# A change to a kernel

A Trainium2 kernel in raw Bass. Each change is traced through the code before it is run; then its result is given, and at the end why.

## The inputs

From the reference program:

~~~python
D_MODEL = 1024
BATCH = 1
SEQ = 256
DEPTH = 2
N_A_LAYERS = DEPTH // 2
N_B_LAYERS = DEPTH - N_A_LAYERS
A_HEADS = 8
A_HEAD_DIM = 128
A_WIDTH = A_HEADS * A_HEAD_DIM
A_CONV = 4
A_CHUNK = 64
B_HEADS = 16
B_GROUPS = 2
B_HPG = B_HEADS // B_GROUPS
B_HEAD_DIM = 64
B_WIDTH = B_HEADS * B_HEAD_DIM
N_BRANCH = 3
L_CMP = 32
CMP_STRIDE = 16
CMP_HIDDEN = 256
L_SLC = 64
N_SEL = 16
WINDOW = 512
Q_BLOCK = 64
NUM_BUCKETS = 32
MAX_DISTANCE = 128
EPS = 1e-6
NEG_INF = -1e30
SEL_BOOST = 1e9
CHUNK = 64
N_MIXERS = 2
N_SB_LAYERS = (DEPTH + 1) // 2
N_RG_LAYERS = DEPTH // 2
SB_HEADS = 16
SB_HEAD_DIM = D_MODEL // SB_HEADS
Q_BLOCK_2 = 128
RG_WIDTH = D_MODEL
RG_BLOCKS = 16
RG_BLOCK_DIM = RG_WIDTH // RG_BLOCKS
RG_CONV = 4
RG_C = 8.0
D_FF = 4 * D_MODEL
_drawn_inputs = setup_inputs
def setup_inputs(seed=0):
    out = dict(first_inputs(seed))
    for name, value in second_inputs(seed + 1).items():
        if name != "x":
            out[name + "_2"] = value
    return out
def setup_inputs(seed=0):
    import zlib
    import numpy as np
    out = dict(_drawn_inputs(seed))
    spreads = {}
    factors = {'rel_bias': 4.528,
     'ada_b': 2.994,
     'norm_g': 6.985,
     'a_onorm_g': 8.0,
     'kv_norm_g': 8.0,
     'cmp_pos_k': 8.0,
     'cmp_pos_v': 8.0,
     'cmp_k_w1': 4.197,
     'cmp_k_w2': 4.169,
     'norm_mix_2': 5.027,
     'norm_mlp_2': 3.659,
     'rg_conv_b_2': 5.342,
     'rg_b_a_2': 64.0,
     'rg_b_x_2': 49.05,
     'norm_final_2': 7.561}
    for name, (base, spread) in spreads.items():
        noise = np.random.default_rng([zlib.crc32(name.encode()), seed]).standard_normal(out[name].shape)
        drawn = base * np.exp(spread * noise) if base else spread * noise
        out[name] = __import__('jax').numpy.asarray(drawn.astype(out[name].dtype))
    for name, factor in factors.items():
        out[name] = (out[name] * factor).astype(out[name].dtype)
    return out
~~~

## The kernel

This version passes the check below. Parts that the changes do not touch are left out, as marked.

~~~python
from contextlib import ExitStack
import numpy as np
import concourse.bass as bass
from concourse import mybir
F32 = mybir.dt.float32
F32R = mybir.dt.float32r
BF16 = mybir.dt.bfloat16
ALU = mybir.AluOpType
ACT = mybir.ActivationFunctionType
AX = mybir.AxisListType.X
P = 128
T = 256
MT = T // P
D = 1024
KC = D // P
# ... lines 16 to 21 stand in the diff
BH, BG, HD = 16, 2, 64
BUCKETS, MAX_DIST = 32, 128
HOT_ROWS = 3 * BUCKETS + 1
L_CMP, CMP_STRIDE = 32, 16
NCMP = (T - L_CMP) // CMP_STRIDE + 1
CMP_HID = 256
DFF = 4 * D
FFG = 512
NFFG = DFF // FFG
RAW_SLOTS, SPLIT_SLOTS = 3, 2
BLK = 2048
# ... lines 33 to 39 stand in the diff
PARAM = {}
_at = 0
for _name, _n in (("c", KC), ("ada_shift0", KC), ("ada_scale0", KC), ("ada_shift1", KC), ("ada_scale1", KC),
                  ("norm_g0", KC), ("norm_g1", KC), ("kv_g", KC), ("a_conv", CONV * 24), ("onorm", 1),
                  ("A_log", AH), ("dt_bias", AH), ("mix0", KC), ("mix1", KC), ("mlp0", KC), ("mlp1", KC),
                  ("rg_conv", CONV * KC), ("rg_conv_b", KC), ("rg_ba", KC), ("rg_bx", KC), ("lam", KC),
# ... lines 46 to 49 left out
def make_consts():
# ... lines 51 to 53 left out
    def put(name, v):
        at, n = CONST[name]
        c[:, at:at + n] = v
    put("ident", a == b)
    put("cum", a <= b)
    put("ones", 1.0)
    put("neg_incl", np.where(b >= a, 0.0, NEG))
    put("neg_strict", np.where(b > a, 0.0, NEG))
    levels = [((a // (2 * s) == b // (2 * s)) & (a % (2 * s) >= s) & (b % (2 * s) < s)) for s in (2, 4, 8, 16, 32, 64)]
    put("level", np.concatenate(levels, axis=1))
    put("level1T", (a // 2 == b // 2) & (b % 2 == 1) & (a % 2 == 0))
    put("suffix", np.where(a >= b, -1.0, 0.0))
# ... lines 66 to 71 stand in the diff
    nf = np.maximum(n, 1).astype(np.float32)
    large = exact + (np.log(nf / np.float32(exact)) / np.float32(np.log(MAX_DIST / exact))
                     * (BUCKETS - exact)).astype(np.int32)
    bucket = np.where(n < exact, n, np.minimum(large, BUCKETS - 1))
    hot = np.zeros((HOT_ROWS, 2 * T - 1), mybir.dt.np(BF16))
    for piece in range(3):
# ... lines 78 to 83 left out
def weight_blocks(I):
    out = []
    def rows(name, w, cols, k0, nk, kind="mm"):
        src = w.rearrange("(c p) n -> p c n", p=P)[:, k0:k0 + nk, cols]
        out.append((kind, name, src, nk, src.shape[2]))
    def ada(layer, n):
        for half in range(2):
            rows(f"ada{layer}", I["ada_w"][layer], slice(n * 512, (n + 1) * 512), 4 * half, 4, "ada")
# ... lines 92 to 94 left out
    def feature_major(name, w, c0, n=256):
        rows(name, w, slice(c0, c0 + n), 0, KC)
# ... lines 97 to 102 left out
    for n in range(2):
        token_major("a_z", a_in, slice(3 * AW + n * 512, 3 * AW + (n + 1) * 512))
        ada(0, 4 + n)
    for n in range(2):
        token_major("a_out", I["a_out_w"][0], slice(n * 512, (n + 1) * 512))
# ... lines 108 to 110 left out
    for w in ("cmp_k_w1", "cmp_v_w1"):
        for half in range(2):
            rows(w, I[w], slice(0, CMP_HID), 8 * half, 8)
# ... lines 114 to 119 left out
    for n in range(6):
        token_major("b_z", b_in, slice(D + n * 512, D + (n + 1) * 512))
        if n in (1, 3):
            ada(1, 4 + n // 2)
    for n in range(2):
        token_major("b_out", I["b_out_w"][0], slice(n * 512, (n + 1) * 512))
# ... lines 126 to 128 left out
    for n in range(2):
        token_major("sb_v", qkv, slice(2 * D + n * 512, 2 * D + (n + 1) * 512))
    for n in range(2):
        token_major("sb_o", I["sb_w_o_2"][0], slice(n * 512, (n + 1) * 512))
    def mlp(layer):
        up = I["mlp_w1_2"][layer]
        down = I["mlp_w2_2"][layer].rearrange("(c p) n -> p c n", p=P)
        for g in range(NFFG + 1):
            if g < NFFG:
                for n in range(2):
                    feature_major(f"up{layer}", up, g * FFG + n * 256)
            if g >= 1:
                for n in range(2):
# ... lines 142 to 148 stand in the diff
    mlp(1)
    return out
class Chain:
    def __init__(self, eng, sem):
        self.eng, self.sem, self.n = eng, sem, 0
    def mark(self, ins):
        ins.then_inc(self.sem, 1)
        self.n += 1
    def settle(self):
        self.eng.wait_ge(self.sem, self.n)
    def link(self, ins):
        self.mark(ins)
        self.settle()
def build(nc, I, O, stop=99):
# ... lines 163 to 167 left out
    first_mm, last_mm = {}, {}
    for m, b in enumerate(mm_raw):
        first_mm.setdefault(blocks[b][1], m)
        last_mm[blocks[b][1]] = m
    with ExitStack() as ctx:
# ... lines 173 to 181 left out
        S = Semaphores()
        G = [ctx.enter_context(nc.psum_tensor(f"G{i}", [P, 512], F32)) for i in range(4)]
        TB = [ctx.enter_context(nc.psum_tensor(f"T{i}", [P, 512], F32)) for i in range(2)]
        X = [ctx.enter_context(nc.psum_tensor(f"X{i}", [P, 512], F32)) for i in range(2)]
# ... lines 186 to 200 left out
        def const(name):
            at, n = CONST[name]
            return consts[:, at:at + n]
# ... lines 204 to 207 left out
        one_col, eps_col = ones[:, 0:1], const("eps")
# ... lines 209 to 286 left out
        with ExitStack() as second:
# ... lines 288 to 302 left out
            with ExitStack() as rg_stage:
# ... lines 304 to 306 left out
                gT = rsb("gT", [P, KC, T])
                xp2 = [rsb(f"xp2{i}", [P, 2, T + CONV - 1]) for i in range(2)]
                xc = rsb("xc", [P, KC, T])
                rr = rsb("rr", [P, KC, T])
                ii = rsb("ii", [P, KC, T])
                th = rsb("th", [P, KC, T])
                den = rsb("den", [P, KC, T])
                sl = rsb("sl", [P, KC])
                sl8 = rsb("sl8", [P, KC])
                nsl8 = rsb("nsl8", [P, KC])
# ... lines 317 to 335 left out
        def _(sp):
            sp.dma_start(params[:, :], I["params"]).then_inc(S["params_in"], 16)
            for b, (kind, _, src, nk, n) in enumerate(blocks):
# ... lines 339 to 345 left out
                sp.dma_start(slot_view(raw[s], b), src).then_inc(S[f"raw_in{s}"], 16)
# ... lines 347 to 352 left out
        def _(pool):
# ... lines 354 to 368 left out
            for i in range(2):
                pool.memset(wbd[i][:, :, :], 0.0).then_inc(S["wbd_zero"], 1)
            pool.wait_ge(S["wbd_zero"], 2)
            for i, w in enumerate(("rg_w_a_2", "rg_w_x_2")):
                src = I[w][0].rearrange("(c two) i j -> two i c j", two=2)
# ... lines 374 to 379 stand in the diff
            n = {"fm": 0, "tm": 0}
            def split_hi(m):
                if m >= len(mm_raw):
                    return
                b = mm_raw[m]
# ... lines 385 to 389 left out
                nc.scalar.activation(w_hi[s][:, 0:nk * w], raw[b % RAW_SLOTS][:, 0:nk * w], ACT.Copy).then_inc(S["w_hi"], 1)
            def log_exp_tables():
                act.preload_act_table_set("natural_log_exp_and_others")
            def norm_stats(r):
# ... lines 394 to 396 left out
                for i, (m, half) in enumerate(HALVES_FIRST if r in (1, 2, 4, 6) else TILES_FIRST):
                    if r > 0:
                        act.wait_ge(S["x_ready"], XR[r] - 3 + i)
                    cs = slice(half * 512, (half + 1) * 512)
                    ch.link(nc.scalar.activation(xn[:, m, cs], xres[:, m, cs], ACT.Square, accum_out=ss[:, half, m:m + 1]))
                    if half == 0:
                        ch.mark(nc.scalar.activation(ss_half[:, m:m + 1], ss[:, 0, m:m + 1], ACT.Identity, scale=1.0 / D,
                                                     bias=eps_col))
                    else:
                        ch.link(nc.scalar.activation(lnss[:, m:m + 1], ss[:, 1, m:m + 1], ACT.Ln, scale=1.0 / D,
                                                     bias=ss_half[:, m:m + 1]))
                        nc.scalar.activation(rstd[:, m:m + 1], lnss[:, m:m + 1], ACT.Exp, scale=-0.5).then_inc(S["rstd"], 1)
            def transposed_hi(call, scale=None, shifted=None, after=None):
                if after is not None:
                    act.wait_ge(S["w_used"], last_mm[after] + 1)
                if shifted is not None:
                    act.wait_ge(S["mod"], shifted + 1)
                for g in range(4):
                    bank = TR_BANK[g]
                    act.wait_ge(S["tr_done"], 4 * TR[call] + g + 1)
                    if scale is None and shifted is None:
                        ins = nc.scalar.activation(hT_hi[:, 2 * g:2 * g + 2, :], bank[:, :].rearrange("p (c t) -> p c t", c=2),
                                                   ACT.Copy)
                    else:
                        for c in range(2):
                            k = 2 * g + c
                            src = bank[:, c * T:(c + 1) * T]
                            if shifted is None:
                                ins = nc.scalar.activation(hT_hi[:, k, :], src, ACT.Copy, scale=scale(k))
                            else:
                                ins = nc.scalar.activation(hT_hi[:, k, :], src, ACT.Identity,
                                                           scale=mod_scale[shifted][:, k:k + 1],
                                                           bias=mod_shift[shifted][:, k:k + 1])
# ... lines 430 to 436 left out
            for g in range(8):
                act.wait_ge(S["toep_done"], g + 1)
                nc.scalar.activation(toep[:, :, g * 32:(g + 1) * 32],
                                     G[g % 4][:, :].rearrange("p (j h) -> p h j", h=BH), ACT.Copy).then_inc(S["toep_out"], 1)
            act.wait_ge(S["toep_done"], 9)
            nc.scalar.activation(bias_cmp[:, :, :, :].rearrange("p q h n -> p q n h"),
                                 TB[0][:, 0:MT * NCMP * BH].rearrange("p (q n h) -> p q n h", q=MT, h=BH),
                                 ACT.Copy).then_inc(S["toep_out"], 1)
# ... lines 445 to 451 left out
            nc.scalar.activation(bal[:, :, :], bal[:, :, :], ACT.Ln, bias=one_col).then_inc(S["ba_ln"], 1)
            nc.scalar.activation(expA[:, :], param("A_log"), ACT.Exp).then_inc(S["ba_ln"], 1)
            act.wait_ge(S["ba_sp"], 1)
            nc.scalar.activation(beta[:, :, :], basp[:, :, 0:8], ACT.Exp, scale=-1.0).then_inc(S["beta"], 1)
            def conv_silu(f):
                act.wait_ge(S["conv"], f + 1)
# ... lines 458 to 460 left out
            for f in range(12):
                m = first_mm["a_qkv"] + f
                act.wait_ge(S["w_used"], m + 1)
                if f >= 2:
                    act.wait_ge(S["conv"], f - 1)
                nc.scalar.activation(xpad[f % 2][:, :, CONV - 1:T + CONV - 1], X[f % 2][:, :].rearrange("p (c t) -> p c t", c=2),
                                     ACT.Copy).then_inc(S["fm_out"], 1)
# ... lines 468 to 486 left out
            nc.scalar.activation(lnn[:, :, :, :].rearrange("p a m h -> p (a m h)"), X[0][:, 0:32], ACT.Ln,
                                 bias=eps_col).then_inc(S["lnn"], 1)
            act.wait_ge(S["lnn"], 1)
            nc.scalar.activation(rq[:, :, :], lnn[:, 0, :, :], ACT.Exp, scale=-0.5).then_inc(S["rq"], 1)
            nc.scalar.activation(eg[:, :, :], gcs[:, 0:2, :], ACT.Exp).then_inc(S["rq"], 1)
            act.wait_ge(S["ge"], 2)
            nc.scalar.activation(kf[:, :, :], ge[:, :, :], ACT.Exp).then_inc(S["rq"], 1)
            act.wait_ge(S["ge"], 3)
            nc.scalar.activation(kdec[:, :], kdec[:, :], ACT.Exp).then_inc(S["rq"], 1)
            for hg in range(2):
                for m in range(MT):
                    act.wait_ge(S["dec_arg"], 2 * (2 * hg + m) + 2)
                    nc.scalar.activation(at_[m][:, :, :], at_[m][:, :, :], ACT.Exp).then_inc(S["dec"], 1)
                    nc.scalar.activation(mt_[m][:, :, :], mt_[m][:, :, :], ACT.Exp).then_inc(S["dec"], 1)
                for m in range(MT):
                    act.wait_ge(S["d1T"], 2 * hg + m + 1)
                    nc.scalar.activation(dd[m][:, :, :], quad(X[m]), ACT.Copy).then_inc(S["d1"], 1)
                act.wait_ge(S["u0"], hg + 1)
                nc.scalar.activation(uu[:, :, :], quad(G[0]), ACT.Copy).then_inc(S["u0_sb"], 1)
                act.wait_ge(S["s1"], hg + 1)
                nc.scalar.activation(s1[:, :, :], quad(G[2]), ACT.Copy).then_inc(S["s1_sb"], 1)
                act.wait_ge(S["v1"], hg + 1)
                nc.scalar.activation(vn[:, :, :], quad(TB[0]), ACT.Copy).then_inc(S["v1_sb"], 1)
            act.wait_ge(S["o_sq"], 1)
            ch.link(nc.scalar.activation(onn[:, :], onn[:, :], ACT.Ln, scale=1.0 / 128, bias=eps_col))
            nc.scalar.activation(onn[:, :], onn[:, :], ACT.Exp, scale=-0.5).then_inc(S["o_rstd"], 1)
# ... lines 513 to 515 left out
            def split_for(m):
                split_hi(m + 2)
# ... lines 518 to 523 left out
            f0 = 12
            act.wait_ge(S["w_used"], m0 + 1)
            for i in range(2):
                for g in range(BG):
                    src = X[0][g * HD:(g + 1) * HD, i * T:(i + 1) * T]
# ... lines 529 to 532 left out
            ins.then_inc(S["fm_out"], 1)
            split_for(m0)
            for br in range(2):
# ... lines 536 to 541 left out
                nc.scalar.activation(vtok[br][:, :, :], bank[:, T:2 * T].rearrange("p (m n) -> p m n", m=MT),
                                     ACT.Copy).then_inc(S["fm_out"], 1)
                split_for(m0 + 1 + br)
            for i, w in enumerate(("cmp_k_w1", "cmp_v_w1")):
                act.wait_ge(S["win"], i + 1)
                nc.scalar.activation(win_hi[i][:, :, :], win[i][:, :, :, :].rearrange("p c g n -> p c (g n)"),
                                     ACT.Copy).then_inc(S["win_hi"], 1)
# ... lines 549 to 565 left out
            nc.scalar.activation(vc[:, :, :], TB[1][0:NCMP, 0:BG * HD].rearrange("p (g d) -> p g d", g=BG),
                                 ACT.Copy).then_inc(S["cmp_v"], 1)
# ... lines 568 to 574 left out
            f0 = 15
            for f in range(4):
                m = first_mm["b_q"] + f
                act.wait_ge(S["w_used"], m + 1)
                nc.scalar.activation(qB[:, 2 * f:2 * f + 2, :], X[(f0 + f) % 2][:, :].rearrange("p (c t) -> p c t", c=2),
                                     ACT.Copy, scale=HD ** -0.5).then_inc(S["fm_out"], 1)
# ... lines 581 to 593 left out
            nc.scalar.activation(pc[:, :, :, :], pc[:, :, :, :], ACT.Exp).then_inc(S["c_exp"], 1)
            act.wait_ge(S["c_tr"], 1)
            nc.scalar.activation(pcT, TB[0][0:8 * NCMP, :], ACT.Copy).then_inc(S["c_trs"], 1)
            for h in range(BH + 1):
                if h < BH:
                    act.wait_ge(S["nmx"], h + 1)
                    for br in range(2):
                        for q in range(MT):
                            i = 2 * br + q
                            sl_ = slice(0, P) if q == 0 else slice(P, 3 * P)
                            ins = nc.scalar.activation(pr[h % 2][:, br, sl_], pr[h % 2][:, br, sl_], ACT.Exp,
                                                       bias=nmx[:, h % 2, i:i + 1], accum_out=esum[:, h, br, q:q + 1])
# ... lines 606 to 608 left out
                if h >= 1:
# ... lines 610 to 612 left out
                    nc.scalar.activation(pT[(h - 1) % 2][:, 0, :], TB[0][:, 0:384], ACT.Copy).then_inc(S["pT0"], 1)
# ... lines 614 to 622 left out
            f0 = 19
            for f in range(8):
# ... lines 625 to 627 left out
                nc.scalar.activation(dst, X[(f0 + f) % 2][:, :].rearrange("p (c t) -> p c t", c=2), ACT.Copy,
                                     scale=HD ** -0.5 if f < 4 else 1.0).then_inc(S["fm_out"], 1)
# ... lines 630 to 641 left out
            for h in range(BH + 2):
                if h < BH:
                    act.wait_ge(S["z_min"], h + 1)
                    ch.link(nc.scalar.activation(es[h % 2][:, :, :], es[h % 2][:, :, :], ACT.Exp))
                    nc.scalar.activation(es[h % 2][:, :, :], es[h % 2][:, :, :], ACT.Ln, bias=one_col).then_inc(S["z_ln"], 1)
                if 1 <= h <= BH:
# ... lines 648 to 651 left out
                    nc.scalar.activation(ws[g % 2][:, :, :], G[g % 4][:, 0:384].rearrange("p (c n) -> p c n", c=3),
                                         ACT.Exp).then_inc(S["w_exp"], 1)
            transposed_hi("o2", after="sb_v")
            for m in range(first_mm["sb_o"], last_mm["sb_o"]):
# ... lines 656 to 658 left out
            def mlp_act(layer, norm, f0):
                norm_stats(norm)
                split_for(last_mm[("sb_o", "rg_o")[layer]])
                transposed_hi(f"m{layer}", scale=lambda k: param(f"mlp{layer}")[:, k:k + 1],
                              after=("sb_o", "rg_o")[layer])
                mu = first_mm[f"up{layer}"]
                for g in range(NFFG + 1):
                    if g < NFFG:
                        m = mu if g == 0 else mu + 2 + 4 * (g - 1)
                        for n_ in range(2):
# ... lines 669 to 672 left out
                            nc.scalar.activation(ur[b % 2][:, :, :], X[(f0 + b) % 2][:, :].rearrange("p (c t) -> p c t", c=2),
                                                 ACT.Relu).then_inc(S["fm_out"], 1)
                            split_for(m + n_)
                            act.wait_ge(S["fm_out"], f0 + b + 1)
# ... lines 677 to 686 left out
            if stop <= 4:
                return
            norm_stats(5)
            split_for(last_mm["down0"])
            act.wait_ge(S["lam_min"], 1)
            ch.link(nc.scalar.activation(sl8[:, :], sl[:, :], ACT.Exp))
# ... lines 693 to 710 stand in the diff
                        ins = nc.scalar.activation(dst[:, k, :], bank[:, (k % 2) * T:(k % 2 + 1) * T], ACT.Sigmoid,
                                                   bias=param(b)[:, k:k + 1])
# ... lines 713 to 735 stand in the diff
                nc.scalar.activation(hT_hi[:, sl2, :], xc[:, sl2, :], ACT.Copy).then_inc(S["rg_hi"], 1)
            for m in range(first_mm["rg_o"], last_mm["rg_o"]):
                split_for(m)
            if stop <= 5:
                return
# ... lines 741 to 743 left out
        def _(dve):
            ch = Chain(dve, S["dve_own"])
            a_next = [0]
            def split_lo(m):
# ... lines 748 to 755 left out
                nc.vector.tensor_tensor(w_lo[s][:, 0:nk * w], raw[b % RAW_SLOTS][:, 0:nk * w],
                                        w_hi[s][:, 0:nk * w].bitcast(F32), ALU.subtract).then_inc(S["w_split"], 1)
# ... lines 758 to 785 left out
            def modulation(layer):
# ... lines 787 to 790 left out
                nc.vector.scalar_tensor_tensor(mod_scale[layer][:, :], mod_tmp[:, :], 1.0, param(f"norm_g{layer}"),
                                               ALU.add, ALU.mult).then_inc(S["mod"], 1)
# ... lines 793 to 808 left out
            def shifted_lo(call, layer):
                for g in range(4):
                    dve.wait_ge(S["hT_hi"], 4 * TR[call] + g + 1)
# ... lines 812 to 820 left out
            for i in range(2):
                nc.vector.memset(xpad[i][:, :, 0:CONV - 1], 0.0).then_inc(S["xpad_zero"], 1)
# ... lines 823 to 843 left out
            dve.wait_ge(S["w_used"], first_mm["a_ba"] + 1)
# ... lines 845 to 859 left out
            for f in range(12):
                m = first_mm["a_qkv"] + f
                split_lo(m + 2)
                dve.wait_ge(S["fm_out"], f + 1)
                if f >= 2:
                    dve.wait_ge(S["conv_silu"], f - 1)
                for k in range(CONV):
                    for c in range(2):
                        acc = cacc[f % 2][:, c, :]
                        src = xpad[f % 2][:, c, k:k + T]
# ... lines 870 to 878 left out
                ins.then_inc(S["conv"], 1)
# ... lines 880 to 890 left out
            nc.vector.scalar_tensor_tensor(cj[:, :, :], lnk, 0.5, gcs[:, 0:2, :], ALU.mult, ALU.add).then_inc(S["ge"], 1)
            ch.link(nc.vector.scalar_tensor_tensor(ge[:, :, :], lnk, -0.5, gcs[:, 0:2, :], ALU.mult, ALU.add))
            nc.vector.tensor_tensor(ge[:, :, :], ge[:, :, :], basp[:, :, 0:8], ALU.subtract).then_inc(S["ge"], 1)
            dve.wait_ge(S["ge"], 2)
            nc.vector.tensor_tensor(kdec[:, :], gcs[:, 2, :], cj[:, 0, :], ALU.subtract).then_inc(S["ge"], 1)
# ... lines 896 to 900 left out
            for hg in range(2):
# ... lines 902 to 922 left out
                for m in range(MT):
                    dve.wait_ge(S["mt"], 2 * hg + m + 1)
                    ch.link(nc.vector.tensor_tensor(ddT[m][:, :, :], mt_[m][:, :, :], four(const("level1T")), ALU.mult))
                    nc.vector.tensor_tensor(ddT[m][:, :, :], four(ident), ddT[m][:, :, :], ALU.subtract).then_inc(S["d1T_sb"], 1)
# ... lines 927 to 952 left out
                nc.vector.tensor_tensor(r1[:, :, :], vb[1][:, :, :], r1[:, :, :], ALU.subtract).then_inc(S["r1"], 1)
# ... lines 954 to 962 left out
            nc.vector.tensor_reduce(onn[:, :], x16, AX, ALU.add).then_inc(S["o_sq"], 1)
# ... lines 964 to 971 left out
            def gate_row(layer):
                dve.wait_ge(S["gate_rows"], layer + 1)
                for i in range(2):
                    nc.vector.tensor_tensor(gate_bc[layer][:, i * 512:(i + 1) * 512], X[i][:, :],
                                            gate_bc[layer][:, i * 512:(i + 1) * 512], ALU.add).then_inc(S["gate_sb"], 1)
            def split_for(m):
                split_lo(m + 2)
            def residual(n, stage, pair, gate=None):
                cs = slice(n * 512, (n + 1) * 512)
                for m in range(MT):
                    if m == 0:
                        dve.wait_ge(S["tile0"], pair + 1)
                    else:
                        dve.wait_ge(S["w_used"], first_mm[stage] + 2 * n + 2)
# ... lines 986 to 989 left out
                    nc.vector.tensor_tensor(xres[:, m, cs], xres[:, m, cs], added, ALU.add).then_inc(S["x_ready"], 1)
# ... lines 991 to 1005 left out
            dve.wait_ge(S["fm_out"], 13)
            for i, w in enumerate(("pos_k", "pos_v")):
                for g in range(BG):
                    base = tok2[i][:, g, :]
                    for c in range(0, 16, 8):
                        src = base[:, 2 * c:2 * c + 16 * NCMP].rearrange("p (n x) -> p x n", x=16)[:, 0:16:2, :]
# ... lines 1012 to 1020 left out
            for i in range(2):
                dve.wait_ge(S["win_hi"], i + 1)
                nc.vector.tensor_tensor(win_lo[i][:, :, :], win[i][:, :, :, :].rearrange("p c g n -> p c (g n)"),
                                        win_hi[i][:, :, :].bitcast(F32), ALU.subtract).then_inc(S["win_lo"], 1)
# ... lines 1025 to 1049 left out
            for q in range(MT):
                for odd in range(2):
                    src = TB[odd][:, q * 8 * NCMP:(q + 1) * 8 * NCMP].rearrange("p (h n) -> p h n", h=8)
# ... lines 1053 to 1056 left out
            nc.vector.tensor_tensor(pc[:, :, :, :].rearrange("p q h n -> p (q h) n"),
                                    pc[:, :, :, :].rearrange("p q h n -> p (q h) n"),
                                    cmx[:, :, :].rearrange("p q h -> p (q h)").unsqueeze(2).to_broadcast([P, MT * BH, NCMP]),
                                    ALU.subtract).then_inc(S["c_arg"], 1)
# ... lines 1061 to 1076 left out
            def gated_heads(h2):
                dve.wait_ge(S["o_head"], 2 * h2 + 2)
                for q in range(MT):
                    src = X[h2 % 2][:, :].rearrange("p (h b q d) -> p q b h d", h=2, b=2, q=MT)[:, q]
# ... lines 1081 to 1121 left out
            for q in range(MT):
                nc.vector.tensor_tensor(xn[:, q, :], xn[:, q, :], sz[:, q, 2, :], ALU.add).then_inc(S["xn_ready"], 1)
# ... lines 1124 to 1150 left out
            def sb_out(g):
                dve.wait_ge(S["sb_pv"], 4 * g + 4)
                for q in range(MT):
                    src = X[g % 2][:, :].rearrange("p (h q d) -> p q h d", h=4, q=MT)[:, q]
# ... lines 1155 to 1169 left out
            def mlp_dve(layer, norm):
# ... lines 1171 to 1173 left out
                f0 = 27 + 24 * layer
                mu = first_mm[f"up{layer}"]
                for g in range(NFFG + 1):
                    if g < NFFG:
                        m = mu if g == 0 else mu + 2 + 4 * (g - 1)
                        for n_ in range(2):
# ... lines 1180 to 1182 left out
                            dve.wait_ge(S["fm_out"], f0 + b + 1)
                            ch.link(nc.vector.tensor_tensor(usq[b % 2][:, :, :], ur[b % 2][:, :, :], ur[b % 2][:, :, :],
                                                            ALU.mult))
                            dve.wait_ge(S["u_hi"], u + 1)
                            nc.vector.tensor_tensor(uT_lo[g % 2][:, 2 * n_:2 * n_ + 2, :], usq[b % 2][:, :, :],
                                                    uT_hi[g % 2][:, 2 * n_:2 * n_ + 2, :].bitcast(F32), ALU.subtract)\
# ... lines 1189 to 1194 left out
                for m in range(MT):
# ... lines 1196 to 1199 left out
                    for n_ in range(2):
                        cs = slice(n_ * 512, (n_ + 1) * 512)
                        nc.vector.tensor_tensor(xres[:, m, cs], xres[:, m, cs], G[2 * m + n_][:, :], ALU.add)\
# ... lines 1203 to 1206 left out
            for i in range(2):
                nc.vector.memset(xp2[i][:, :, 0:CONV - 1], 0.0).then_inc(S["xp2_zero"], 1)
            ch.mark(nc.vector.tensor_scalar(nsl8[:, :], param("lam"), -1.0, None, ALU.mult))
            ch.settle()
            nc.vector.tensor_scalar(sl[:, :], nsl8[:, :], 30.0, None, ALU.min).then_inc(S["lam_min"], 1)
            norm_apply(5)
            dve.wait_ge(S["lam_ln"], 1)
            ch.link(nc.vector.tensor_tensor(sl[:, :], nsl8[:, :], sl8[:, :], ALU.max))
            nc.vector.tensor_scalar(sl8[:, :], sl[:, :], 8.0, None, ALU.mult).then_inc(S["lam8"], 1)
            nc.vector.tensor_scalar(nsl8[:, :], sl[:, :], -8.0, None, ALU.mult).then_inc(S["lam8"], 1)
            transposed_lo("rg", scale=lambda k: param("mix1")[:, k:k + 1])
            split_for(last_mm["down0"])
# ... lines 1219 to 1232 stand in the diff
                            ins = nc.vector.tensor_scalar(acc, src, wconv[:, k, kc:kc + 1], param("rg_conv_b")[:, kc:kc + 1],
                                                          ALU.mult, ALU.add)
                        else:
                            ins = nc.vector.scalar_tensor_tensor(acc, src, wconv[:, k, kc:kc + 1], acc, ALU.mult, ALU.add)
                        if (k, c) != (CONV - 1, 1):
                            ch.mark(ins)
# ... lines 1239 to 1260 stand in the diff
                sl2 = slice(2 * c, 2 * c + 2)
                dve.wait_ge(S["rg_hi"], c + 1)
                nc.vector.tensor_tensor(hT_lo[:, sl2, :], xc[:, sl2, :], hT_hi[:, sl2, :].bitcast(F32), ALU.subtract)\
                    .then_inc(S["rg_lo"], 1)
            project("rg_o", 16)
# ... lines 1266 to 1274 left out
        def _(pe):
# ... lines 1276 to 1286 left out
                n["mm"] += 1
                pe.wait_ge(S["w_split"], m + 1)
                s, b = m % SPLIT_SLOTS, mm_raw[m]
                return m, slot_view(w_hi[s], b), slot_view(w_lo[s], b)
            def hT(k, m=None):
# ... lines 1292 to 1298 stand in the diff
                for c in range(2):
                    for k in range(KC):
                        if c == 0:
                            fresh(call, k)
                        cs = slice(c * P, (c + 1) * P)
                        ins = passes(bank[:, c * T:(c + 1) * T], (hi[:, k, cs], lo[:, k, cs]), hT(k), k == 0, k == KC - 1)
                ins.then_inc(S["w_used"], 1)
            def token_blocks(banks, call=None):
                for half in range(2):
                    _, hi, lo = take()
                    for m in range(MT):
                        for c in range(4):
                            k = 4 * half + c
                            if m == 0:
                                fresh(call, k)
                            ins = passes(banks[m][:, :], hT(k, m), (hi[:, c, :], lo[:, c, :]), k == 0, k == KC - 1)
                        if (half, m) == (1, 0):
                            ins.then_inc(S["tile0"], 1)
                    ins.then_inc(S["w_used"], 1)
            def transposes(call):
                for m in range(MT):
                    pe.wait_ge(S["xn_ready"], XN[call] - 1 + m)
# ... lines 1321 to 1360 left out
            for f in range(12):
                if f >= 2:
                    pe.wait_ge(S["fm_out"], f - 1)
# ... lines 1364 to 1371 left out
            pe.wait_ge(S["fm_out"], 12)
# ... lines 1373 to 1476 left out
            for br in range(2):
                bank = X[(1 + br) % 2]
                if br == 1:
                    pe.wait_ge(S["fm_out"], 13)
# ... lines 1481 to 1515 left out
            pe.wait_ge(S["fm_out"], 15)
# ... lines 1517 to 1527 left out
            for f in range(4):
                if f >= 2:
                    pe.wait_ge(S["fm_out"], 15 + f - 1)
# ... lines 1531 to 1537 left out
            pe.wait_ge(S["fm_out"], 19)
# ... lines 1539 to 1612 left out
            for f in range(8):
                if f >= 2:
                    pe.wait_ge(S["fm_out"], 19 + f - 1)
# ... lines 1616 to 1618 left out
            pe.wait_ge(S["fm_out"], 27)
# ... lines 1620 to 1659 left out
            for b in range(2):
                token_blocks(G[2 * b:2 * b + 2], "o2" if b == 0 else None)
            if stop <= 3:
                return
            def mlp_pe(layer):
                transposes(f"m{layer}")
                f0 = 27 + 24 * layer
                for g in range(NFFG + 1):
                    if g < NFFG:
                        for n_ in range(2):
                            b = f0 + 2 * g + n_
                            if 2 * g + n_ >= 2:
                                pe.wait_ge(S["fm_out"], b - 1)
                            feature_block(X[b % 2], f"m{layer}" if 2 * g + n_ == 0 else None)
                    if g >= 1:
                        q = g - 1
                        for n_ in range(2):
                            _, hi, lo = take()
                            pe.wait_ge(S["u_lo"], 2 * NFFG * layer + 2 * q + n_ + 1)
                            for m in range(MT):
                                ms = slice(m * P, (m + 1) * P)
# ... lines 1681 to 1684 left out
                                                     (hi[:, c, o * 512:(o + 1) * 512], lo[:, c, o * 512:(o + 1) * 512]),
                                                     q == 0 and k == 0, q == NFFG - 1 and k == 3)
                                if q == NFFG - 1 and (n_, m) == (1, 0):
                                    ins.then_inc(S["mlp_tile0"], 1)
                            ins.then_inc(S["w_used"], 1)
            mlp_pe(0)
# ... lines 1691 to 1703 stand in the diff
                for i in range(2):
                    for k in (2 * c, 2 * c + 1):
# ... lines 1706 to 1714 stand in the diff
BLOCK_STOP = [0]
_DIRECT = ["x", "rel_bias", "ada_w", "ada_b", "a_in_w", "a_out_w", "kv_w", "cmp_k_w1", "cmp_k_w2", "cmp_v_w1",
           "cmp_v_w2", "b_in_w", "b_out_w", "final_g", "mlp_w1_2", "mlp_w2_2", "sb_w_qkv_2", "sb_w_o_2",
           "rg_w_in_2", "rg_w_a_2", "rg_w_x_2", "rg_w_o_2", "norm_final_2"]
def host_arrays(inputs):
    a = {k: np.ascontiguousarray(inputs[k]) for k in _DIRECT}
# ... lines 1721 to 1724 left out
    parts = {
# ... lines 1726 to 1735 left out
        "rg_conv": cols(inputs["rg_conv_w_2"][0]), "rg_conv_b": cols(inputs["rg_conv_b_2"]),
# ... lines 1737 to 1747 left out
    ins = {k: nc.dram_tensor(f"in_{k}", v.shape, mybir.dt.from_np(v.dtype), kind="ExternalInput").ap()
           for k, v in arrays.items()}
# ... lines 1750 to 1753 left out
~~~

## The check

Each version is built for the chip and then run in the instruction-level simulator with its race detector on. The run must end, and the outputs must be finite and agree with the reference within bounds. A version can fail by a data race, a semaphore race, a deadlock, NaN or inf, wrong values, a read of memory that it has not written, or a refusal by the build. The simulator fills memory that was never written with NaN and refuses most reads of bytes that still belong to an earlier tile.

## Change 1, to the kernel above

~~~diff
--- before.py
+++ after.py
@@ -16,6 +16,7 @@
 EPS = 1e-6
 NEG = -1e30
 BIG = 3e38
+TINY = 1e-19
 AH = 8
 AW = AH * 128
 CONV = 4
@@ -33,7 +34,7 @@
 CONST = {}
 _at = 0
 for _name, _n in (("ident", P), ("cum", P), ("ones", P), ("neg_incl", P), ("neg_strict", P), ("level", 6 * P),
-                  ("level1T", P), ("suffix", P), ("neg_ones", P), ("blockmask", 8), ("eps", 1)):
+                  ("level1T", P), ("suffix", P), ("neg_ones", P), ("blockmask", 8), ("eps", 1), ("tiny", 1)):
     CONST[_name] = (_at, _n)
     _at += _n
 NCONST = _at
@@ -66,6 +67,7 @@
     put("neg_ones", -1.0)
     put("blockmask", (i[:, None] // NCMP) == np.arange(8)[None, :])
     put("eps", EPS)
+    put("tiny", TINY)
     dist = np.arange(2 * T - 1) - (T - 1)
     n = np.maximum(dist, 0)
     exact = BUCKETS // 2
@@ -142,7 +144,7 @@
                     c0 = (g - 1) * 4 + 2 * n
                     out.append(("mm", f"down{layer}", down[:, c0:c0 + 2, :], 2, D))
     mlp(0)
-    for n in range(8):
+    for n in (4, 5, 6, 7, 0, 1, 2, 3):
         feature_major("rg_in", I["rg_w_in_2"][0], n * 256)
     for n in range(2):
         token_major("rg_o", I["rg_w_o_2"][0], slice(n * 512, (n + 1) * 512))
@@ -374,6 +376,10 @@
                 for half in range(2):
                     hp = slice(half * 64, half * 64 + 64)
                     pool.dma_start(wbd[i][hp, :, hp], src[half]).then_inc(S["wbd_in"], 16)
+            for c in range(4):
+                sl2 = slice(2 * c, 2 * c + 2)
+                pool.wait_ge(S["rg_sig"], c + 1)
+                nc.gpsimd.tensor_tensor(ii[:, sl2, :], ii[:, sl2, :], xc[:, sl2, :], ALU.mult).then_inc(S["rg_ix"], 1)
         @block.scalar
         def _(act):
             ch = Chain(act, S["act_own"])
@@ -693,18 +699,18 @@
             nc.scalar.activation(sl8[:, :], sl8[:, :], ACT.Ln, bias=one_col).then_inc(S["lam_ln"], 1)
             transposed_hi("rg", scale=lambda k: param("mix1")[:, k:k + 1], after="down0")
             f0 = 27 + 16
-            for f in range(8):
+            def rg_block(f):
                 m = first_mm["rg_in"] + f
                 act.wait_ge(S["w_used"], m + 1)
                 src = X[(f0 + f) % 2][:, :].rearrange("p (c t) -> p c t", c=2)
                 if f < 4:
-                    nc.scalar.activation(gT[:, 2 * f:2 * f + 2, :], src, ACT.Gelu_apprx_tanh).then_inc(S["fm_out"], 1)
+                    if f >= 2:
+                        act.wait_ge(S["rg_conv"], f - 1)
+                    nc.scalar.activation(xp2[f % 2][:, :, CONV - 1:T + CONV - 1], src, ACT.Copy).then_inc(S["fm_out"], 1)
                 else:
-                    if f >= 6:
-                        act.wait_ge(S["rg_conv"], f - 5)
-                    nc.scalar.activation(xp2[f % 2][:, :, CONV - 1:T + CONV - 1], src, ACT.Copy).then_inc(S["fm_out"], 1)
+                    nc.scalar.activation(gT[:, 2 * (f - 4):2 * (f - 4) + 2, :], src, ACT.Copy).then_inc(S["fm_out"], 1)
                 split_for(m)
-            for c in range(4):
+            def rg_sigmoids(c):
                 act.wait_ge(S["rg_gates"], c + 1)
                 for k in (2 * c, 2 * c + 1):
                     for dst, bank, b in ((rr, G[c % 2], "rg_ba"), (ii, G[2 + c % 2], "rg_bx")):
@@ -713,23 +719,49 @@
                         if (k, b) != (2 * c + 1, "rg_bx"):
                             ch.mark(ins)
                 ins.then_inc(S["rg_sig"], 1)
-            act.wait_ge(S["rg_sig"], 4)
-            ch.settle()
-            act.wait_ge(S["lam8"], 2)
-            for c in range(4):
+                act.wait_ge(S["rg_sig"], c + 1)
+                ch.settle()
+                act.wait_ge(S["lam8"], 2)
                 for k in (2 * c, 2 * c + 1):
-                    ins = nc.scalar.activation(th[:, k, :], rr[:, k, :], ACT.Tanh, scale=sl8[:, k:k + 1])
-                    if k % 2 == 0:
-                        ch.mark(ins)
-                ins.then_inc(S["rg_tanh"], 1)
+                    ch.mark(nc.scalar.activation(th[:, k, :], rr[:, k, :], ACT.Tanh, scale=sl8[:, k:k + 1]))
+            def rg_logs(c):
+                sl2 = slice(2 * c, 2 * c + 2)
+                ch.settle()
+                nc.scalar.activation(den[:, sl2, :], th[:, sl2, :], ACT.Ln, bias=one_col).then_inc(S["rg_logs"], 1)
+                act.wait_ge(S["rg_logs"], 2 * c + 1)
+                nc.scalar.activation(th[:, sl2, :], th[:, sl2, :], ACT.Ln, scale=2.0, bias=const("tiny"))\
+                    .then_inc(S["rg_logs"], 1)
+                for k in (2 * c, 2 * c + 1):
+                    ch.mark(nc.scalar.activation(rr[:, k, :], rr[:, k, :], ACT.Exp, scale=nsl8[:, k:k + 1]))
+            def rg_root(c):
+                sl2 = slice(2 * c, 2 * c + 2)
+                act.wait_ge(S["rg_diff"], c + 1)
+                ch.settle()
+                nc.scalar.activation(th[:, sl2, :], th[:, sl2, :], ACT.Exp, scale=0.5).then_inc(S["rg_mult"], 1)
+            for f in range(3):
+                rg_block(f)
+            rg_sigmoids(0)
+            rg_block(3)
+            rg_sigmoids(1)
+            rg_block(4)
+            rg_sigmoids(2)
+            rg_sigmoids(3)
             log_exp_tables()
-            for k in range(KC):
-                ch.mark(nc.scalar.activation(rr[:, k, :], rr[:, k, :], ACT.Exp, scale=nsl8[:, k:k + 1]))
+            rg_logs(0)
+            rg_block(5)
+            rg_logs(1)
+            rg_root(0)
+            rg_block(6)
+            rg_logs(2)
+            rg_root(1)
+            rg_logs(3)
+            rg_root(2)
+            rg_block(7)
+            rg_root(3)
             for c in range(4):
                 sl2 = slice(2 * c, 2 * c + 2)
-                act.wait_ge(S["rg_ratio"], c + 1)
-                ch.link(nc.scalar.activation(th[:, sl2, :], th[:, sl2, :], ACT.Ln, scale=2.0))
-                nc.scalar.activation(th[:, sl2, :], th[:, sl2, :], ACT.Exp, scale=0.5).then_inc(S["rg_mult"], 1)
+                act.wait_ge(S["fm_out"], f0 + 5 + c)
+                nc.scalar.activation(gT[:, sl2, :], gT[:, sl2, :], ACT.Gelu_apprx_tanh).then_inc(S["rg_gelu"], 1)
             for c in range(4):
                 sl2 = slice(2 * c, 2 * c + 2)
                 act.wait_ge(S["rg_y"], c + 1)
@@ -1219,14 +1251,11 @@
             dve.wait_ge(S["xp2_zero"], 2)
             wconv = param("rg_conv").rearrange("p (k c) -> p k c", k=CONV)
             f0 = 27 + 16
-            for f in range(8):
-                split_for(first_mm["rg_in"] + f)
-                if f < 4:
-                    continue
+            def conv(f):
                 dve.wait_ge(S["fm_out"], f0 + f + 1)
                 for k in range(CONV):
                     for c in range(2):
-                        kc = 2 * (f - 4) + c
+                        kc = 2 * f + c
                         acc = xc[:, kc, :]
                         src = xp2[f % 2][:, c, k:k + T]
                         if k == 0:
@@ -1239,22 +1268,32 @@
                     if k < CONV - 1:
                         ch.settle()
                 ins.then_inc(S["rg_conv"], 1)
-            dve.wait_ge(S["rg_conv"], 4)
-            for c in range(4):
+            def rg_diff(c):
                 sl2 = slice(2 * c, 2 * c + 2)
-                dve.wait_ge(S["rg_tanh"], c + 1)
-                ch.link(nc.vector.tensor_scalar(den[:, sl2, :], th[:, sl2, :], 1.0, None, ALU.add))
-                ch.link(nc.vector.reciprocal(den[:, sl2, :], den[:, sl2, :]))
-                nc.vector.scalar_tensor_tensor(th[:, sl2, :], th[:, sl2, :], 1e-19, den[:, sl2, :], ALU.max, ALU.mult)\
-                    .then_inc(S["rg_ratio"], 1)
-                ch.mark(nc.vector.tensor_tensor(ii[:, sl2, :], ii[:, sl2, :], xc[:, sl2, :], ALU.mult))
-            for c in range(4):
+                dve.wait_ge(S["rg_logs"], 2 * c + 2)
+                nc.vector.tensor_tensor(th[:, sl2, :], th[:, sl2, :], den[:, sl2, :], ALU.subtract).then_inc(S["rg_diff"], 1)
+            def rg_scan(c):
                 sl2 = slice(2 * c, 2 * c + 2)
                 dve.wait_ge(S["rg_mult"], c + 1)
-                ch.settle()
+                dve.wait_ge(S["rg_ix"], c + 1)
                 ch.link(nc.vector.tensor_tensor(ii[:, sl2, :], ii[:, sl2, :], th[:, sl2, :], ALU.mult))
                 for k in (2 * c, 2 * c + 1):
                     ch.mark(nc.vector.tensor_tensor_scan(den[:, k, :], rr[:, k, :], ii[:, k, :], 0.0, ALU.mult, ALU.add))
+            for f in range(8):
+                split_for(first_mm["rg_in"] + f)
+                if f < 4:
+                    conv(f)
+                elif f >= 5:
+                    rg_diff(f - 5)
+                if f == 6:
+                    rg_scan(0)
+            rg_scan(1)
+            rg_diff(3)
+            rg_scan(2)
+            rg_scan(3)
+            for c in range(4):
+                sl2 = slice(2 * c, 2 * c + 2)
+                dve.wait_ge(S["rg_gelu"], c + 1)
                 ch.settle()
                 nc.vector.tensor_tensor(xc[:, sl2, :], den[:, sl2, :], gT[:, sl2, :], ALU.mult).then_inc(S["rg_y"], 1)
             for c in range(4):
@@ -1292,7 +1331,9 @@
                 sl = slice(0, T) if m is None else slice(m * P, (m + 1) * P)
                 return hT_hi[:, k, sl], hT_lo[:, k, sl]
             def fresh(call, k):
-                if call is not None and k % 2 == 0:
+                if call == "rg_y" and k % 2 == 0:
+                    pe.wait_ge(S["rg_lo"], k // 2 + 1)
+                elif call is not None and k % 2 == 0:
                     pe.wait_ge(S["hT_lo"], 4 * TR[call] + k // 2 + 1)
             def feature_block(bank, call=None):
                 _, hi, lo = take()
@@ -1691,13 +1732,12 @@
             if stop <= 4:
                 return
             transposes("rg")
-            for f in range(8):
+            def rg_block(f):
                 b = 27 + 16 + f
                 if f >= 2:
                     pe.wait_ge(S["fm_out"], b - 1)
                 feature_block(X[b % 2], "rg" if f == 0 else None)
-            pe.wait_ge(S["wbd_in"], 64)
-            for c in range(4):
+            def rg_gates(c):
                 pe.wait_ge(S["rg_conv"], c + 1)
                 if c >= 2:
                     pe.wait_ge(S["rg_sig"], c - 1)
@@ -1706,9 +1746,19 @@
                         ins = dt32(G[2 * i + c % 2][:, (k % 2) * T:(k % 2 + 1) * T], wbd[i][:, k, :], xc[:, k, :],
                                    start=True, stop=True)
                 ins.then_inc(S["rg_gates"], 1)
-            pe.wait_ge(S["rg_lo"], 4)
+            for f in range(3):
+                rg_block(f)
+            pe.wait_ge(S["wbd_in"], 64)
+            rg_gates(0)
+            rg_block(3)
+            rg_gates(1)
+            rg_block(4)
+            rg_gates(2)
+            rg_gates(3)
+            for f in range(5, 8):
+                rg_block(f)
             for b in range(2):
-                token_blocks(G[2 * b:2 * b + 2])
+                token_blocks(G[2 * b:2 * b + 2], "rg_y" if b == 0 else None)
             if stop <= 5:
                 return
             mlp_pe(1)
~~~

### Trace

1. The diff in its order.
   - `TINY`, and a `"tiny"` column at the end of `CONST`, filled by `put("tiny", TINY)`.
   - `weight_blocks`: the `rg_in` blocks are loaded in column order 4,5,6,7,0,1,2,3.
   - Pool: four multiplies of `ii` by `xc`, each waiting on `rg_sig` and incrementing `rg_ix`.
   - ACT: the block loop becomes `rg_block(f)`, with `xp2` for f<4 and raw `gT` for f>=4. The sigmoid, tanh, `rg_logs` and `rg_root` steps are interleaved, and GELU moves to the end with `rg_gelu`.
   - DVE: `conv(f)` runs for f<4, `rg_diff` and `rg_scan` are interleaved with `split_for`, and `rg_gelu` is awaited before `rg_y`.
   - PE: `fresh` waits on `rg_lo` for call `"rg_y"`. `rg_block` and `rg_gates` are interleaved over banks X and G.

2. Constants and columns. `const("tiny")` is a [P,1] slice, and a bias may be a per-partition pointer operand. `th = Ln(2*th + 1e-19)` stays finite for tanh equal to 0. The new column follows `eps`, and `put` writes it. The block order makes f = 0..3 columns 1024..2047, the half that previously went to `xp2` at f = 4..7. `kc = 2 * f + c` and `gT[:, 2 * (f - 4)...]` match that order. This closes.

3. Does Pool read finished bytes? For c=0 it waits for `rg_sig` 1, which is incremented by the last of four sigmoids. The Trainium skill states that the ScalarE queue is strict FIFO, and `transposed_hi` likewise signals a group by its last activation. `xc` of pair 0 is ordered through `rg_conv` 1, then PE `rg_gates` 1, then `rg_sig` 1. All operands are in SBUF, which is legal for Pool. DVE takes `ii` only after `rg_ix` c+1. This closes.

4. Is the in-place chain on `th`, `den` and `rr` ordered? After `rg_sig` c+1 and `ch.settle()`, tanh reads `rr` and writes `th`, both marked. `rg_logs(c)` settles, writes `den` (`rg_logs` 2c+1), waits for that value, then overwrites `th` (2c+2). The Exp on `rr` comes after the settle. `rg_diff(c)` waits for 2c+2. `rg_root(c)` waits for `rg_diff` c+1 and settles before its Exp, so `rg_mult` c+1 also covers `rr` for the scan. The scan overwrites `den` after `rg_diff`'s read through that same chain. This closes.

5. PSUM. X alternates with b. PE block f waits for `fm_out` ≥ b-1 = f0+f-1, meaning that block f-2 has been copied. For f=5 that is f0+4, so block 3 is out. `rg_gates(2)` reuses G[0] and G[2] after `rg_sig` 1, and `rg_gates(3)` reuses G[1] and G[3] after `rg_sig` 2. `token_blocks` on G[0:2] waits for `rg_lo`, which is downstream of all sigmoids. This closes.

6. Can the new orders on ACT, DVE and PE complete? The weight splits link them. In the ACT section, `split_for(m)` is `split_hi(m + 2)`, incrementing `w_hi`. In the DVE section, `split_for(m)` is `split_lo(m + 2)`, computing raw minus `w_hi[s][:, 0:nk * w].bitcast(F32)`. Name the `rg_in` blocks 0..7, and the `rg_o` mm blocks 8 onward. `split_for(last_mm["down0"])` produces block 1 on both sides. Block k+2 is then produced by ACT in `rg_block(k)` and by DVE at loop trip k.

7. First trips. ACT `rg_block(0)` gives hi 2, and DVE trip 0 takes lo 2 and runs conv(0). PE blocks 0,1,2 run, then gates(0) on `rg_conv` 1. ACT blocks 1 and 2 give hi 3 and hi 4. Sigmoids(0) needs `rg_gates` 1, which arrives. PE block 3 needs lo 3 from DVE trip 1, which needs only ACT block 1. ACT block 3 needs `rg_conv` 2 and gives hi 5. No cycle appears.

8. Middle trips. ACT block 4 gives hi 6. DVE trip 3 takes lo 5 and conv(3), and trip 4 takes lo 6. Gates(2) and gates(3) proceed, then sigmoids 2 and 3. ACT `rg_logs(0)` brings `rg_logs` to 2. `rg_block(5)` gives hi 7, so DVE trip 5 passes lo 7 and does `rg_diff(0)`, giving `rg_diff` = 1. ACT `rg_logs(1)` brings 4, and `rg_root(0)` passes. `rg_block(6)` gives hi 8. DVE trip 6 takes lo 8, then `rg_diff(1)` gives `rg_diff` = 2, then `rg_scan(0)`.

9. Last trips. ACT goes on with `rg_logs(2)`, `rg_root(1)` (needs 2, present), `rg_logs(3)`, then `rg_root(2)`, which executes `act.wait_ge(S["rg_diff"], c + 1)` with value 3. Where does the third increment come from? DVE trip f=7 first calls `split_for(first_mm["rg_in"] + f)`, which is split_lo of block 9, and only then `rg_diff(f - 5)` = `rg_diff(2)`.

10. Could hi 9 exist by then? It is written only by ACT `rg_block(7)`, through `split_for(m)` with m = first+7. The ACT list reads `rg_root(2)`, `rg_block(7)`, `rg_root(3)`. So ACT must leave `rg_root(2)` before writing hi 9, while DVE must have hi 9 before reaching `rg_diff(2)`. Block 9 exists, since `rg_o` and mlp(1) follow, so the `m >= len(mm_raw)` return does not apply.

11. Does DVE actually wait for hi 9? The body of `split_lo` before the subtract is left out. The subtract reads the ACT output, and `S["w_hi"]` is incremented at each hi split. Without a wait on it, that cross-engine read would be unordered in the version that passes. A count of m+1 for block 9 cannot be reached by other increments, because each hi split adds exactly one. Queue order on ACT and DVE gives no bypass.

12. Can another engine break the cycle? PE can finish block 7, whose lo came in trip 5 and whose bank was released by `fm_out` f0+6. It then stops at `rg_lo` 1. Pool finishes its four multiplies. Neither touches `rg_diff` or `w_hi`. SP may load raw data but cannot write hi 9.

13. Weighing. Operands, banks and in-place orders close. The crossed pair, ACT at `rg_root(2)` needing `rg_diff` 3 and DVE at lo 9 needing hi 9 from `rg_block(7)`, is met on every schedule. The only unprinted link is the wait inside `split_lo`, which the data flow requires. The forecast is that the run stops with ACT and DVE waiting on each other.

Verdict before the run: it deadlocks (chance of passing: 3 in 100).

### Result

The version deadlocked.

~~~text
DeadlockException: Deadlock detected!
simulate(): machine quiescent with 42 timeline(s) still parked — deadlock:
  core 0 I-10853: parked on SemWait { wait: SyncWait { sync_type: semaphore, id: 96, ant_name: Some("barrier_Pool_Activation_PE_DVE_SP_gather"), wait_mode: sem_ge_imm, wait_value: Some(4), wait_reg: None }, receive_overhead_ns: 8 }
  core 0 I-1615: parked on SemWait { wait: SyncWait { sync_type: semaphore, id: 186, ant_name: Some("rg_diff"), wait_mode: sem_ge_imm, wait_value: Some(3), wait_reg: None }, receive_overhead_ns: 4 }
  core 0 I-317: parked on SemWait { wait: SyncWait { sync_type: semaphore, id: 105, ant_name: Some("w_split"), wait_mode: sem_ge_imm, wait_value: Some(107), wait_reg: None }, receive_overhead_ns: 0 }
  core 0 I-3459: parked on SemWait { wait: SyncWait { sync_type: semaphore, id: 127, ant_name: Some("w_hi"), wait_mode: sem_ge_imm, wait_value: Some(107), wait_reg: None }, receive_overhead_ns: 7 }
  core 0 I-9501: parked on SemWait { wait: SyncWait { sync_type: semaphore, id: 236, ant_name: Some("rg_lo"), wait_mode: sem_ge_imm, wait_value: Some(1), wait_reg: None }, receive_overhead_ns: 29 }
[cut]
~~~

## Trying a fix

Steps 9 and 10 found this fault: ACT is parked on `rg_diff` 3 in `rg_root(2)`, DVE on `w_hi` 107, the split that only `rg_block(7)` supplies. That block can precede `rg_root(2)`; moving this one line keeps the interleaving.

~~~diff
--- before.py
+++ after.py
@@ -756,6 +756,6 @@
             rg_root(1)
             rg_logs(3)
+            rg_block(7)
             rg_root(2)
-            rg_block(7)
             rg_root(3)
             for c in range(4):
~~~

PE can finish block 7 from the lo of trip 5 and `fm_out` 49 of block 5, so ACT passes `rg_block(7)` and supplies the missing split. DVE then gives `rg_diff` 3, and after `rg_scan(1)` 4. Roots 0 and 1 already follow blocks 5 and 6. The remaining risk is a fault hidden until now: the late GELU, the Pool product, the new logarithms or the finer `rg_lo` waits. Their printed orders close. Chance of passing: 86 in 100.

The patched version passed the check.

The pass confirms that issuing `rg_block(7)` before `rg_root(2)` frees both engines, and it shows no second fault under this check; the patched version was not run on a chip. The patch cures the fault by reordering alone: no wait is added, and the interleaving stays. It gives up only the place of `rg_root(2)` ahead of the last block. That ACT gets through the split in `rg_block(7)` rested on left-out lines of `split_hi`; the pass shows that it does. By the printed orders, calling `rg_diff(f - 5)` ahead of `split_for` in DVE trip 7 would also break the cycle.

## Why change 1 failed

The rule comes from the code: two in-order streams deadlock when each holds, behind its own wait, the increment that the other is waiting for. Before the change ACT and DVE finished the splits of all eight `rg_in` trips before any exchange over tanh and ratio, so the two exchanges could not cross. A chip would hang too; the Trainium skill's hang-debugging page lists unsatisfiable semaphore waits as a cause.

The trace in hindsight. The trace's forecast of a deadlock was right, and steps 9 and 10 decided it. Step 11 rested on left-out lines, the wait inside `split_lo`; the message settles that doubt, since it shows a park on `w_hi`. Step 12's stop of PE at `rg_lo` 1 is confirmed as well. The patched version keeps the data order and banks of steps 3 to 5 and passes.

To carry over. When a change interleaves a producer-consumer exchange between two engines into a loop that also carries a second exchange the other way, walk both issue orders to the last trip. Check that no increment stands behind a wait whose own increment stands, on the other engine, behind that engine's wait for the first increment.
